# A change to a kernel

A Trainium2 kernel in raw Bass. Each change is traced through the code before it is run; then its result is given, and at the end why.

## The inputs

From the reference program:

~~~python
D_MODEL = 1024
BATCH = 1
SEQ = 512
DEPTH = 2
GRID_W = 64
CTX_LEN = 256
CHUNK = GRID_W
N_EVEN = (DEPTH + 1) // 2
N_ODD = DEPTH // 2
EPS = 1e-6
GDN_HEADS = 4
GDN_DK = 128
GDN_DV = 128
GDN_QK = GDN_HEADS * GDN_DK
GDN_V = GDN_HEADS * GDN_DV
SHORT_CONV = 3
GLA_HEADS = 4
GLA_DK = 64
GLA_DV = 128
GLA_QK = GLA_HEADS * GLA_DK
GLA_V = GLA_HEADS * GLA_DV
GLA_GATE_RANK = 16
GLA_GATE_TAU = 16.0
AB_SIZES = (GDN_QK, GDN_QK, GDN_V, GDN_V, 2 * GDN_HEADS, 2 * GDN_HEADS, GLA_QK, GLA_QK, GLA_V, GLA_V, 2 * GLA_GATE_RANK)
AB_SPLITS = tuple(sum(AB_SIZES[: i + 1]) for i in range(len(AB_SIZES) - 1))
AB_WIDTH = sum(AB_SIZES)
MIX_WIDTH = GDN_V + GLA_V
HY_ORDER = 2
HY_SHORT = 3
HY_EMB = 33
HY_BANDS = (HY_EMB - 1) // 2
HY_HIDDEN = 64
HY_MIN_DECAY = math.log(1e-2) / 1.5
HY_MAX_DECAY = math.log(1e-2) / 0.3
HY_SHIFT = 0.05
D_FF = -(-8 * D_MODEL // (3 * 256)) * 256
D_FF_2 = 2816
FFN_RES_SCALE = 0.5
RMS_EPS = 1e-6
PLE_DIM = 256
QBLK = 128
A_HEADS = 8
B_HEADS = 8
def setup_inputs(seed=0):
    out = dict(first_inputs(seed))
    for name, value in second_inputs(seed + 1).items():
        if name != "x":
            out[name + "_2"] = value
    return out
def setup_inputs(seed=0):
    import zlib
    import numpy as np
    out = dict(_drawn_inputs(seed))
    spreads = {}
    factors = {'c_ctx': 3.422,
     'norm1_w': 6.455,
     'norm2_w': 6.483,
     'gdn_norm_w': 8.0,
     'gla_gate_b': 8.0,
     'gla_norm_w': 8.0,
     'hy_pos_b1': 3.112,
     'hy_freq': 8.0,
     'ple_norm_2': 200.0,
     'ev_sinks_2': 18.161,
     'ev_cq_norm_2': 8.0,
     'ev_ckv_norm_2': 6.489,
     'ffb_norm_2': 8.0,
     'od_b_f_2': 22.44,
     'od_w_in_2': 5.12,
     'od_w_out_2': 5.211}
    for name, (base, spread) in spreads.items():
        noise = np.random.default_rng([zlib.crc32(name.encode()), seed]).standard_normal(out[name].shape)
        drawn = base * np.exp(spread * noise) if base else spread * noise
        out[name] = jnp.asarray(drawn.astype(out[name].dtype))
    for name, factor in factors.items():
        out[name] = (out[name] * factor).astype(out[name].dtype)
    return out
~~~

## The kernel

This version passes the check below. Parts that the changes do not touch are left out, as marked.

~~~python
import math
import numpy as np
import concourse.bass as bass
from concourse import mybir
from concourse.alu_op_type import AluOpType as ALU
F32 = mybir.dt.float32
F32R = mybir.dt.float32r
I32 = mybir.dt.int32
ACT = mybir.ActivationFunctionType
AX = mybir.AxisListType
D = 1024
L = 512
# ... lines 13 to 17 left out
K = 1024
BASE = 16512
R0 = 82 * K
# ... lines 21 to 43 left out
    def put(self, name, *keys, n=1):
        s = self.sem(name)
        self.count[name] += n
        self.newest = (name, self.count[name])
        for key in keys:
            assert key not in self.value, key
            self.value[key] = self.newest
        return s, n
# ... lines 52 to 54 left out
    def at(self, key):
        if key in self.value:
            name, v = self.value[key]
        elif self.known:
            name, v = self.known[key]
        else:
            name, v = "unknown", 1
        return self.sem(name), v
    def now(self):
        name, v = self.newest
        return self.sems[name], v
# ... lines 66 to 68 left out
        self.held, self.turn, self.bank = {}, {}, {}
# ... lines 70 to 73 left out
        before = self.held.get(i)
        self.held[i] = group
        assert group not in self.bank, group
        self.bank[group] = i
        return self.psum[i], before
    def of(self, group):
        return self.psum[self.bank[group] if group in self.bank else self.known.get(group, 0)]
# ... lines 81 to 88 left out
    def add(self, key, name, lead, r0, nk, c0, ncols, split=True):
        c = Chunk(len(self.list), len(self.split) if split else None, (name, lead), r0, nk, c0, ncols)
        self.list.append(c)
        if split:
            self.split.append(c)
        assert key not in self.by, key
        self.by[key] = c
# ... lines 96 to 113 left out
        ("a1", "ffa_w_gate_up_2", "ffa_w_gate_up_2", FF, "ffa_w_down_2", (1,)),
        ("b1", "ffb_w_gate_up_2", "ffb_w_gate_up_2", FF, "ffb_w_down_2", (1,)))
LATE = {"n5": ("ffa", 0), "n7": ("ffb", 0), "n8": ("ple", 0), "n9": ("ffa", 1), "n11": ("ffb", 1), "n12": ("ple", 1),
        "n6": ("mix", 0), "n10": ("mix", 1)}
EARLY = ("n1", "n2", "n3", "n13")
# ... lines 119 to 124 stand in the diff
    def mod(upto):
        x = done[0]
        if x < upto:
            i, cc = MODS[x]
            W.add(("mod", x), "mod_w", (i,), 0, 8, cc * 256, 256, False)
            done[0] += 1
    def lin(st, name, kt, c0, ncols, upto=0):
        for cc in range(0, ncols, 256):
# ... lines 133 to 135 left out
    def ffn(i):
        st, wg, wu, uoff, wd, lead = FFNS[i]
        for part, c0, nch in FFN_PARTS:
# ... lines 139 to 141 left out
            for cc in range(4):
                if (st[0], part, cc) == ("b", 1, 2):
                    W.add(("pu" + st[1], 0), "ple_w_proj_2", lead, 0, 2, 0, D, False)
                if (st, part, cc) == ("a1", 1, 2):
# ... lines 146 to 152 stand in the diff
    mod(MODS_PROJ)
    mod(MODS_PROJ)
    W.bar()
    lin("z0", "ab_w_in", 8, 1536, 512)
# ... lines 157 to 179 left out
        for cc in range(4):
            W.add(("pg%d" % li, cc), "ple_w_gate_2", (li,), 0, 8, cc * 256, 256)
    return W
class Kern:
    def __init__(self, nc, I, out, known_events, known_banks):
        self.nc, self.I, self.out = nc, I, out
        self.ev = Events(nc, known_events)
        self.psum = [nc.alloc_psum_tensor(f"ps{i}", [128, 512], F32) for i in range(8)]
        self.bk = Banks(self.psum, known_banks)
        self.W = weights_in_order()
        self.named = {}
        sb = self.sb
        self.pk = sb("pk", [128, PKW], 0)
        self.ident = sb("ident", [128, 128], 4 * K)
        self.ones = sb("ones", [128, 128], 4 * K + 512)
        self.onesD = sb("onesD", [128, 128], 5 * K)
        self.cols = sb("cols", [128, 512], 5 * K + 512)
# ... lines 197 to 200 left out
        self.rstd = sb("rstd", [128, L], 80 * K)
        self.sq = [sb(f"sq{i}", [128, 512], R0 + (118 + 2 * i) * K) for i in range(3)]
        self.X = self.two("X", 0)
        self.X2 = self.two("X2", 82 * K)
        self.X7 = self.two("X7", 0, 8, LT)
# ... lines 206 to 208 left out
        self.eps = self.cols[:, 446:447]
        self.eps2 = self.cols[:, 447:448]
        self.gain5 = self.cols[:, 448:456]
        self.root5 = self.cols[:, 456:464]
        self.rcol = self.cols[:, 465:469]
        self.spare = self.cols[:, 469:470]
        cols = self.cols
        self.cs = cols[:, 0:16].rearrange("p (k w) -> p k w", w=2)
        self.mv = [cols[:, 16 + 96 * i:112 + 96 * i].rearrange("p (m w) -> p m w", w=2) for i in range(2)]
    def sb(self, name, shape, off, dt=F32):
        n = self.named[name] = self.named.get(name, -1) + 1
        return self.nc.alloc_sbuf_tensor_at(f"{name}_{n}" if n else name, shape, dt, offset=BASE + off)
# ... lines 221 to 223 left out
    def col(self, name, i=0, n=1, rows=128):
        o = PK[name][0]
        return self.pk[0:rows, o + i:o + i + n]
# ... lines 227 to 244 left out
    def A(self, i, j):
        base = 208 + 32 * i + 8 * j
        return lambda m: self.cols[:, base + m:base + m + 1]
    def M(self, i, j, w=0):
        return lambda m: self.mv[i][:, 8 * j + m, w:w + 1]
    def wcol(self, name, i):
        return lambda m: self.col(name, i * 8 + m)
def room(k, pe, group, among=ALL7):
    ps, before = k.bk.take(group, among)
    if before is not None:
        pe.wait_ge(*k.ev.at(("out",) + before))
    return ps
# ... lines 257 to 272 left out
def split_lo(k, dve, n):
    c = k.W.split[n]
    dve.wait_ge(*k.ev.at(("hi", n)))
    dve.tensor_tensor(k.part(k.wlo, c), k.raw(c), k.part(k.whi, c).bitcast(F32), ALU.subtract).then_inc(
# ... lines 277 to 286 left out
def quarter_lo(k, dve, n, q):
    c = k.W.split[n]
    dve.wait_ge(*k.ev.at(("hi quarter", n, q)))
    dve.tensor_tensor(quarter(k.part(k.wlo, c), q), quarter(k.raw(c), q), quarter(k.part(k.whi, c), q).bitcast(F32),
                      ALU.subtract).then_inc(*k.ev.put("dve_wlo", *([("lo", n), ("raw free", c.j)] if q == 3 else [])))
# ... lines 292 to 303 left out
def tr(k, pe, o, a):
    n = a.shape[0]
    return pe.transpose(o, a, k.ident[0:n, 0:n])
# ... lines 307 to 316 left out
    for st, m, key, s, M, ends in blocks:
# ... lines 318 to 320 left out
    for kk in range(kt):
        for x in xkeys(kk):
            pe.wait_ge(*k.ev.at(x))
        for st, m, key, s, M, ends in blocks:
# ... lines 325 to 334 left out
        for m, key, s, M, ends in blocks[:together] if after is not None else ():
            after(m, ends)
    for m, key, s, M, ends in blocks[together:]:
# ... lines 338 to 342 left out
        for t0, n in widths:
# ... lines 344 to 376 left out
def square_act(k, act, tag, i, src, n=L, made=None):
# ... lines 378 to 380 left out
    act.activation(k.sq[i % 3][0:src.shape[0], 0:n], src, ACT.Square).then_inc(*k.ev.put("act_sq", ("sq", tag, i)))
def sum_pe(k, pe, tag, i, last, ps, lhs, n=L):
    pe.wait_ge(*k.ev.at(("sq", tag, i)))
    pe.matmul(ps[:, 0:n], lhs[:, :], k.sq[i % 3][:, 0:n], start=i == 0, stop=i == last).then_inc(
        *k.ev.put("pe_sum", ("summed", tag, i)))
def std_act(k, act, tag, last, ps, dst, n=L):
    act.wait_ge(*k.ev.at(("summed", tag, last)))
    act.activation(dst, ps[:, 0:n], ACT.Sqrt, bias=k.eps2 if tag == "n5" else k.eps).then_inc(*k.ev.put("act_std", ("std", tag), ("out", "sum", tag)))
def rstd_dve(k, dve, tag, dst):
    dve.wait_ge(*k.ev.at(("std", tag)))
    dve.reciprocal(dst, dst).then_inc(*k.ev.put("dve_rstd", ("rstd", tag)))
def apply_act(k, act, tag, nk, n, B, X, x0=0, between=None):
    for i in range(nk):
        if between is not None:
            between(i)
        act.wait_ge(*k.ev.at(("xt", tag, i)))
        hi, src = X[0][:, i, x0:x0 + n], k.sq[i % 3][:, 0:n]
        if B is None:
            act.activation(hi, src, ACT.Copy).then_inc(*k.ev.put("act_x", ("xhi", tag, i)))
        else:
            act.activation(hi, src, ACT.Identity, bias=B(i)).then_inc(*k.ev.put("act_x", ("xhi", tag, i)))
def apply_dve(k, dve, tag, src, nk, n, rs, A, B, X, x0=0, between=None):
    def low(i):
        hi, lo, xt = X[0][:, i, x0:x0 + n].bitcast(F32), X[1][:, i, x0:x0 + n], k.sq[i % 3][:, 0:n]
        dve.wait_ge(*k.ev.at(("xhi", tag, i)))
        if B is None:
            dve.tensor_tensor(lo, xt, hi, ALU.subtract).then_inc(*k.ev.put("dve_x", ("x", tag, i)))
        else:
            dve.scalar_tensor_tensor(lo, xt, B(i), hi, ALU.add, ALU.subtract).then_inc(*k.ev.put("dve_x", ("x", tag, i)))
    for i in range(nk):
        if between is not None:
            between(i)
        if i == 0:
            dve.wait_ge(*k.ev.at(("rstd", tag)))
        elif i >= 3:
            dve.wait_ge(*k.ev.at(("x", tag, i - 3)))
        dve.scalar_tensor_tensor(k.sq[i % 3][:, 0:n], src(i), A(i), rs, ALU.mult, ALU.mult).then_inc(
            *k.ev.put("dve_xt", ("xt", tag, i), *rs_done(k, tag, i == nk - 1)))
        if i > 0:
            low(i - 1)
    low(nk - 1)
def early_sq_act(k, act, tag, m):
# ... lines 423 to 425 left out
    act.activation(k.sq[m % 2][:, :], k.h[:, m, :], ACT.Square).then_inc(*k.ev.put("act_sq", ("sq", tag, m)))
def early_pool(k, pool, tag):
    acc = k.sq[2][:, :]
    for m in range(1, pool_squares(tag)):
        pool.wait_ge(*k.ev.at(("sq", tag, m)))
        if m > 1:
            pool.wait_ge(*k.ev.at(("sqsum", tag, m - 1)))
        pool.tensor_tensor(acc, k.sq[0][:, :] if m == 1 else acc, k.sq[m % 2][:, :], ALU.add).then_inc(
# ... lines 434 to 440 left out
        ps = k.bk.of(("busy", tag))
    else:
        ps = room(k, pe, ("busy", tag))
# ... lines 444 to 446 left out
        ins = pe.matmul(ps[:, :], w[:, 0:128], w[:, 0:512], start=True, stop=True)
# ... lines 448 to 450 left out
    ps, n = k.psum[NB], pool_squares(tag)
# ... lines 452 to 460 left out
def spread_pe(k, pe, tag):
    if tag in NEXT_CHUNK:
        keep_busy_pe(k, pe, tag, 2, False)
    ps = room(k, pe, ("rs", tag))
    pe.wait_ge(*k.ev.at(("rcol", tag)))
    for t in range(4):
        ins = pe.matmul(ps[:, t * 128:t * 128 + 128], k.rcol[:, t:t + 1].to_broadcast([128, 128]), k.ident[:, :], start=True,
                        stop=True)
    ins.then_inc(*k.ev.put("pe_sum", ("rstd", tag)))
# ... lines 470 to 472 left out
    ps = k.psum[NB]
    pe.wait_ge(*k.ev.at(("sqsum", tag, 7)))
    for t in range(4):
        ins = pe.matmul(ps[:, t:t + 1], k.sq[2][:, t * 128:t * 128 + 128], k.onesD[:, 0:1], start=t == 0, stop=t == 3)
    ins.then_inc(*k.ev.put("pe_sum", ("summed", tag, 7)))
def late_rs_act(k, act, tag):
    act.wait_ge(*k.ev.at(("rstd", tag)))
    act.activation(k.rstd[:, :], k.bk.of(("rs", tag))[:, :], ACT.Copy).then_inc(
        *k.ev.put("act_std", ("rs copy", tag), ("out", "rs", tag)))
def h_norm_act(k, act, tag):
    if tag in COMPACT:
        act.wait_ge(*k.ev.at(("summed", tag, 7)))
        act.activation(k.rcol, k.psum[NB][:, 0:4], ACT.Sqrt, bias=k.eps).then_inc(*k.ev.put("act_std", ("std", tag)))
# ... lines 486 to 497 left out
def h_apply_act(k, act, tag, B, between=None):
    apply_act(k, act, tag, 8, L, B, k.X, between=between)
def h_apply_dve(k, dve, tag, A, B, between=None):
# ... lines 501 to 512 left out
def gained_act(k, act, tag, m):
    act.wait_ge(*k.ev.at(("h", tag, m)))
    act.activation(gained_x(k, tag)[0][:, m, :], k.h[:, m, :], ACT.Copy, scale=late_gain(k, tag, m)).then_inc(
# ... lines 516 to 518 left out
    act.activation(k.sq[m % 2][:, :], k.h[:, m, :], ACT.Square, scale=k.root5[:, m:m + 1] if tag == "n5" else 1.0).then_inc(
        *k.ev.put("act_sq", ("sq", tag, m)))
def gained_dve(k, dve, tag, m):
    X = gained_x(k, tag)
    dve.wait_ge(*k.ev.at(("xhi", tag, m)))
    dve.scalar_tensor_tensor(X[1][:, m, :], k.h[:, m, :], late_gain(k, tag, m), X[0][:, m, :].bitcast(F32), ALU.mult,
                             ALU.subtract).then_inc(*k.ev.put("dve_x", ("x", tag, m)))
def gained_pool(k, pool, tag):
    acc = k.sq[2][:, :]
    for m in range(1, 8):
        pool.wait_ge(*k.ev.at(("sq", tag, m)))
        if m > 1:
            pool.wait_ge(*k.ev.at(("sqsum", tag, m - 1)))
        pool.tensor_tensor(acc, k.sq[0][:, :] if m == 1 else acc, k.sq[m % 2][:, :], ALU.add).then_inc(
            *k.ev.put("pool_sq", ("sqsum", tag, m)))
def gained_sum_pe(k, pe, tag):
    pe.wait_ge(*k.ev.at(("sqsum", tag, 7)))
    pe.matmul(k.psum[NB][:, :], k.onesD[:, :], k.sq[2][:, :], start=True, stop=True).then_inc(
        *k.ev.put("pe_sum", ("summed", tag, 7)))
def own_norm_pool(k, pool):
    ev, tmp, acc = k.ev, k.sq[0][:, :], k.sq[1][:, :]
# ... lines 540 to 547 left out
def own_norm_pe(k, pe):
    pe.wait_ge(*k.ev.at(("std", "n5")))
    pe.wait_ge(*k.ev.at(("own sum", 7)))
    pe.matmul(k.psum[NB][:, :], k.onesD[:, :], k.sq[1][:, :], start=True, stop=True).then_inc(
        *k.ev.put("pe_sum", ("summed", "n4", 7)))
def own_norm_dve(k, dve, c):
    if c == 2:
        rstd_dve(k, dve, "n4", k.sq[0][:, :])
    for i in {3: (0, 1, 2), 4: (3, 4, 5), 5: (6, 7)}.get(c, ()):
        if i == 0:
            dve.wait_ge(*k.ev.at(("rstd", "n4")))
        dve.scalar_tensor_tensor(k.h[:, i, :], k.h[:, i, :], k.col("fin1", i), k.sq[0][:, :], ALU.mult, ALU.mult).then_inc(
            *k.ev.put("dve_h"))
def scaled_residual_dve(k, dve, group, tag, m, gate, ps, tmp):
    dve.wait_ge(*k.ev.at(("mm",) + group))
    dve.wait_ge(*k.ev.now())
    dve.tensor_tensor(tmp, ps[:, :], k.rstd[:, :], ALU.mult).then_inc(*k.ev.put("dve_h", ("out",) + group))
# ... lines 565 to 567 left out
def outlin_pe(k, pe, st, tag, X, xkeys, step=None, first=0, stops=()):
    def after(m, ends):
        if step is not None and m in stops:
            step()
    lin_pe(k, pe, st, keys_of(st, D), 8, X, xkeys, after=after, first=first)
    if tag in EARLY:
        early_pe(k, pe, tag)
def root_table(k, act):
    act.activation(k.spare, k.eps, ACT.Sqrt)
def outlin_act(k, act, st, tag):
    for m, key, s, M, ends in groups(k, keys_of(st, D)):
# ... lines 579 to 589 left out
def outlin_dve(k, dve, st, tag, gate, step=None):
    for m, key, s, M, ends in groups(k, keys_of(st, D)):
        last = m == 5 and step is not None
# ... lines 593 to 599 left out
        if m == 7 and step is not None:
# ... lines 601 to 604 left out
            next_lo(k, dve, key)
        if ends and m < 7 and step is not None:
            step()
def start_mem(k):
    k.ctxT = k.sb("ctxT", [128, 8, LC], R0 + 64 * K)
# ... lines 610 to 616 stand in the diff
    for j in range(NR):
        load_chunk(k, sp, j)
    sp.dma_start(k.h[:, :, :], k.I["xT"].rearrange("(k p) t -> p k t", p=128)).then_inc(
        *ev.put("d_x", ("in", "x"), n=16))
    sp.dma_start(k.ident[:, :], k.I["ident"]).then_inc(*ev.put("d_ident", ("in", "ident"), n=16))
    for j in range(NR, 9):
        load_chunk(k, sp, j)
    sp.dma_start(k.ctxT[:, :, :], k.I["ctxT"].rearrange("(k p) t -> p k t", p=128)).then_inc(
        *ev.put("d_ctx", ("in", "ctx"), n=16))
# ... lines 626 to 650 stand in the diff
    pe.wait_ge(*k.ev.at(("squares", "nc")))
    for t in range(2):
        ins = pe.matmul(ps[:, t:t + 1], k.sqc[:, 0, t * 128:t * 128 + 128], k.onesD[:, 0:1], start=True, stop=True)
    ins.then_inc(*k.ev.put("pe_sum", ("summed", "nc", 7)))
def ctx_spread_pe(k, pe):
    ps = room(k, pe, ("rs", "nc"), (5,))
    pe.wait_ge(*k.ev.at(("rcol", "nc")))
    for t in range(2):
        ins = pe.matmul(ps[:, t * 128:t * 128 + 128], k.rcol[:, t:t + 1].to_broadcast([128, 128]), k.ident[:, :], start=True,
                        stop=True)
    ins.then_inc(*k.ev.put("pe_sum", ("rstd", "nc")))
def start_act(k, act):
# ... lines 663 to 686 stand in the diff
    apply_act(k, act, "nc", 8, LC, k.M(0, 0, 1), k.X7, L)
def khalf(x, g):
    return x.rearrange("p (g c) -> p g c", g=2)[:, g, :]
def split_half_hi(k, act, g):
    c = k.W.split[0]
    act.wait_ge(*k.ev.at(("raw", c.j)))
    act.activation(khalf(k.part(k.whi, c), g), khalf(k.raw(c), g), ACT.Copy).then_inc(
        *k.ev.put("act_whi", ("hi half", g)))
def split_half_lo(k, dve, g):
    c = k.W.split[0]
# ... lines 697 to 734 stand in the diff
    dve.memset(k.eps2, EPS * EPS)
    dve.memset(k.ones[:, :], 1.0)
    dve.memset(k.onesD[:, :], 1.0 / D).then_inc(*ev.put("dve_const", "consts"))
    for a in k.pad:
# ... lines 739 to 741 left out
    dve.memset(k.cols[:, 430:445], 0.0).then_inc(*ev.put("dve_proj"))
    dve.wait_ge(*ev.now())
    dve.memset(k.cols[:, 437:438], 1.0).then_inc(*ev.put("dve_proj", "e8"))
    dve.wait_ge(*ev.at(("in", "pk")))
    dve.tensor_tensor(k.gain5, k.col("fin1", 0, 8), k.col("ffa", 0, 8), ALU.mult)
    dve.tensor_tensor(k.root5, k.col("fin1", 0, 8), k.col("fin1", 0, 8), ALU.mult).then_inc(*ev.put("dve_mod", "gain5"))
    def mod_out(cc):
# ... lines 749 to 786 stand in the diff
    k.macc1 = k.sb("macc", [128, 256], R0 + 112 * K)
    k.mslot = [k.sb("mslot", [128, 8, 256], R0 + (88 + 8 * i) * K) for i in range(3)]
def macc_of(k, x):
    return k.macc_proj[max(0, x + 4 - MODS_PROJ)] if x < MODS_PROJ else k.macc1
# ... lines 791 to 798 left out
    i, cc = MODS[x]
    src = k.I["mod_w"][i][:, cc * 256:cc * 256 + 256].rearrange("(k p) c -> p k c", p=128)
    sp.dma_start(k.mslot[x % 3][:, :, :], src).then_inc(*k.ev.put(f"d_mod{x % 3}", ("mod raw", x), n=16))
def mod_fin_pe(k, pe, x):
    ps = room(k, pe, ("modf", x), AB5 if x < 6 else ALL7)
    pe.wait_ge(*k.ev.at(("macc", x)))
    for s in range(2):
        ins = pe.matmul(ps[:, s:s + 1], macc_of(k, x)[:, s * 128:s * 128 + 128], k.ones[:, 0:1], start=True, stop=True)
    ins.then_inc(*k.ev.put("pe_mod", ("mm", "modf", x)))
def mod_fin_dve(k, dve, x):
    i, cc = MODS[x]
    dve.wait_ge(*k.ev.at(("mm", "modf", x)))
    dve.tensor_tensor(k.mv[i][:, 2 * cc:2 * cc + 2, 0], k.bk.of(("modf", x))[:, 0:2], k.col("modb", 48 * i + 2 * cc, 2),
                      ALU.add).then_inc(*k.ev.put("dve_mod", ("out", "modf", x)))
# ... lines 813 to 823 left out
def mod_sum_dve(k, dve, x):
    (raw, there), acc = mod_slot(k, x), macc_of(k, x)[:, :]
    dve.wait_ge(*k.ev.at(there))
    dve.tensor_scalar(acc, raw[:, 0, :], k.cs[:, 0, 0:1], None, ALU.mult).then_inc(*k.ev.put("dve_mod"))
    for kk in range(1, 8):
        dve.wait_ge(*k.ev.now())
        ins = dve.scalar_tensor_tensor(acc, raw[:, kk, :], k.cs[:, kk, 0:1], acc, ALU.mult, ALU.add)
        ins.then_inc(*k.ev.put("dve_mod", *([("macc", x)] if kk == 7 else [])))
    if x < MODS_PROJ:
        k.ev.also(("raw free", k.W[("mod", x)].j))
def mod_gain(k, dve, i, j, x):
    name, sc = (("n1", 8), ("n1", 8), ("n2", 32))[j]
    base = 208 + 32 * i + 8 * j
    dve.wait_ge(*k.ev.at(("out", "modf", x)))
    dve.scalar_tensor_tensor(k.cols[:, base:base + 8], k.mv[i][:, sc:sc + 8, 0], 1.0, k.col(name, 8 * i, 8), ALU.add,
                             ALU.mult).then_inc(*k.ev.put("dve_mod", ("A", i, j)))
class Steps:
    def __init__(self, step, lo, hi, end=None, first=True):
        self.step, self.x, self.lo, self.hi, self.end, self.first = step, lo, lo, hi, end, first
# ... lines 843 to 874 left out
def late_pe(k, pe, m):
    buf = k.pad[m % 2]
    if m < 8:
        for d0, c0, n in qk_parts(m):
            pe.wait_ge(*k.ev.at(("sqn", m, d0)))
            ps = k.psum[5 if d0 == 0 else 6]
            ins = pe.matmul(ps[0:8, 0:n], k.cols[:, 437 - m:445 - m], buf[:, d0:d0 + n],
                            start=m == 0 or (d0 > 0 and m == 4), stop=m == 7)
        ins.then_inc(*k.ev.put("pe_late", ("late", m)))
    else:
        for t0, c0, n in V_PARTS:
            ps = room(k, pe, ("vt", m, t0), AB5)
            pe.wait_ge(*k.ev.at(("silu", m)))
            for j in range(n):
                ins = tr(k, pe, ps[:, j * 128:j * 128 + 128], buf[:, c0 + j * 128:c0 + j * 128 + 128])
            ins.then_inc(*k.ev.put("pe_late", ("mm", "vt", m, t0), *([("late", m)] if t0 else [])))
def scale_pe(k, pe, m):
    for t0, n in ((0, L), (L, LC))[0:1 if m < 4 else 2]:
        ps = room(k, pe, ("qkn", m, t0), AB5)
# ... lines 894 to 896 left out
        pe.matmul(ps[:, 0:n], k.ident[0:8, m:m + 1].to_broadcast([8, 128]), k.ss[:, t0:t0 + n], start=True,
# ... lines 898 to 900 left out
    for t0, n in ((0, L), (L, LC))[0:1 if m < 4 else 2]:
# ... lines 902 to 905 left out
def proj_pe(k, pe):
# ... lines 907 to 923 left out
    for t0, n in W2:
        for m in range(2):
            room(k, pe, ("qkv", m, t0), AB5)
        if t0:
            ctx_spread_pe(k, pe)
# ... lines 929 to 934 stand in the diff
            for m in range(2):
                o = slice(m * 128, m * 128 + 128)
                ins = mm3(pe, k.bk.of(("qkv", m, t0))[:, 0:n], wh[:, kk, o], wl[:, kk, o], k.X7[0][:, kk, t0:t0 + n],
                          k.X7[1][:, kk, t0:t0 + n], kk == 0, kk == 7)
# ... lines 939 to 941 left out
    lin_pe(k, pe, "qkv", keys_of("qkv", 1536), 8, k.X7, lambda kk: (), W2, AB5, after, first=2)
# ... lines 943 to 947 left out
    lin_pe(k, pe, "glx", keys_of("glx", 64), 8, k.X7, lambda kk: (), W2, after=side)
    late_pe(k, pe, 11)
    lin_pe(k, pe, "lq", keys_of("lq", 256), 8, k.X7, lambda kk: (), after=side)
    gates_pe(k, pe)
    la_pe(k, pe, 0)
    lin_pe(k, pe, "lk", keys_of("lk", 256), 8, k.X7, lambda kk: (), W2, after=side)
# ... lines 954 to 960 left out
    lintok_pe(k, pe, "lv", keys_of("lv", 512), 8, k.X7, 6, after=behind)
    k.ev.also(("end", "proj", "pe"))
LA_TILES = ((4, 5, 0), (3, 1, 2))
def gates_pe(k, pe):
    ev = k.ev
    ps = room(k, pe, ("gab cols",))
    for t0, n in W2:
        pe.wait_ge(*ev.at(("out", "glx", 0, t0)))
    for t in range(6):
        ins = tr(k, pe, ps[:, t * 16:t * 16 + 16], k.gab[:, tok(t)])
    ins.then_inc(*ev.put("pe_prep", ("mm", "gab cols")))
# ... lines 972 to 975 left out
        ps = room(k, pe, ("la", t))
# ... lines 977 to 981 left out
    ps = room(k, pe, ("cc",))[:, 0:96].rearrange("p (f d t h) -> p f d t h", f=2, d=2, t=6)
# ... lines 983 to 986 left out
def gates_exp_act(k, act):
    ev = k.ev
# ... lines 989 to 991 left out
    act.activation(k.bx[:, :, :], pv[:, :, 8:16], ACT.Exp, scale=-1.0).then_inc(*ev.put("act_prep", "bx0", ("out", "gab cols")))
    act.wait_ge(*ev.at("gx1"))
    act.activation(k.spl, k.spl, ACT.Exp, scale=-1.0).then_inc(*ev.put("act_prep", "spl exp"))
def gates_ln_act(k, act):
    act.wait_ge(*k.ev.at("spl exp"))
    act.activation(k.spl, k.spl, ACT.Ln, bias=1.0).then_inc(*k.ev.put("act_prep", "gx2"))
def la_exp_act(k, act, b):
    for i, t in enumerate(LA_TILES[b]):
        act.wait_ge(*k.ev.at(("la abs", t)))
        act.activation(k.lae[i][:, :], k.lae[i][:, :], ACT.Exp, scale=-1.0).then_inc(*k.ev.put("act_prep", ("la exp", t)))
def la_ln_act(k, act, b):
    for i, t in enumerate(LA_TILES[b]):
        act.wait_ge(*k.ev.at(("la exp", t)))
        act.activation(k.lae[i][:, :], k.lae[i][:, :], ACT.Ln, bias=1.0).then_inc(*k.ev.put("act_prep", ("la ln", t)))
def cc_act(k, act):
    act.wait_ge(*k.ev.at(("mm", "cc")))
    ps = k.bk.of(("cc",))[:, 0:96].rearrange("p (f d t h) -> p f d t h", f=2, d=2, t=6)
# ... lines 1009 to 1012 left out
def gates_abs_dve(k, dve):
    ev = k.ev
    dve.wait_ge(*ev.at(("mm", "gab cols")))
# ... lines 1016 to 1023 left out
    ev = k.ev
# ... lines 1025 to 1043 left out
def la_dve(k, dve, b):
    for i, t in enumerate(LA_TILES[b]):
        dve.wait_ge(*k.ev.at(("la ln", t)))
        dve.scalar_tensor_tensor(k.lax[i][:, :], k.lax[i][:, :], 0.0, k.lae[i][:, :], ALU.min, ALU.subtract).then_inc(
# ... lines 1048 to 1051 left out
        ins = dve.tensor_tensor(k.cc[:, 4, d], k.cc[:, 2, d], k.bx[:, :, 4 * d:4 * d + 4], ALU.mult)
# ... lines 1053 to 1067 left out
def proj_act(k, act):
    ev = k.ev
    for m, key, s, M, ends in groups(k, keys_of("qkv", 1536)):
# ... lines 1071 to 1077 left out
        for t0, n in W2:
# ... lines 1079 to 1086 left out
        if m < 8:
# ... lines 1088 to 1092 left out
            for d0, c0, n in qk_parts(m):
                act.wait_ge(*ev.at(("silu", m)))
                act.activation(buf[:, d0:d0 + n], dst[:, d0:d0 + n], ACT.Square).then_inc(
# ... lines 1096 to 1098 left out
        if m == 8:
            for t0, n in ((0, L), (L, LC)):
                act.wait_ge(*ev.at(("ss+", t0)))
                act.activation(k.ss[:, t0:t0 + n], k.ss[:, t0:t0 + n], ACT.Sqrt).then_inc(
# ... lines 1103 to 1106 left out
        for m, key, s, M, ends in groups(k, keys_of(st, n)):
# ... lines 1108 to 1130 left out
    for t0, c0, n in V_PARTS:
# ... lines 1132 to 1140 left out
def plain_act(k, act, st, m, M):
    for t0, n in plain_widths(st):
        act.wait_ge(*k.ev.at(("mm", st, m, t0)))
        act.activation(plain_of(k, st, m, M)[:, t0:t0 + n], k.bk.of((st, m, t0))[0:M, 0:n], ACT.Copy, scale=plain_scale(st)).then_inc(
            *k.ev.put("act_proj", ("out", st, m, t0)))
def plain_dve(k, dve, st, m, M):
    for t0, n in plain_widths(st):
        dve.wait_ge(*k.ev.at(("mm", st, m, t0)))
        dve.tensor_scalar(plain_of(k, st, m, M)[:, t0:t0 + n], k.bk.of((st, m, t0))[0:M, 0:n], plain_scale(st), None, ALU.mult).then_inc(
            *k.ev.put("dve_proj", ("out", st, m, t0)))
def glx_dve(k, dve):
    for t0, n in W2:
# ... lines 1153 to 1156 left out
    ev, buf = k.ev, k.pad[m % 2]
# ... lines 1158 to 1172 left out
    ev = k.ev
# ... lines 1174 to 1181 left out
    for m, key, s, M, ends in groups(k, keys_of("qkv", 1536)):
# ... lines 1183 to 1208 left out
        for m, key, s, M, ends in groups(k, keys_of(st, n)):
# ... lines 1210 to 1311 left out
    k.cc = k.sb("cc", [128, 5, 2, 6, 4], R0 + 107 * K)
# ... lines 1313 to 1349 left out
    ev = k.ev
# ... lines 1351 to 1359 left out
    ev, put, t = k.ev, k.ev.put, TTS[d][j]
# ... lines 1361 to 1370 left out
        ps = bank("eR")
# ... lines 1372 to 1374 left out
        ps = bank("kk")
        both(ps, lambda hh: k.kT[:, h0 + hh, tok(t)], lambda hh: k.kT[:, h0 + hh, tok(t)]).then_inc(*put(sig, ("mm", "kk") + me))
    elif s == "at":
        ps = bank("at")
        both(ps, lambda hh: k.kT[:, h0 + hh, tok(t)], lambda hh: k.qT[:, h0 + hh, tok(t)]).then_inc(*put(sig, ("mm", "at") + me))
    elif s == "NT":
        ps = bank("NT")
# ... lines 1382 to 1386 left out
        ps = bank("BT")
        pe.wait_ge(*ev.at(("BT",) + me))
        pe.wait_ge(*ev.at(("X",) + me))
        ins = both(ps, lambda hh: k.BT[:, d, h0 + hh], lambda hh: X[:, hh])
# ... lines 1391 to 1396 left out
        ps = bank("X")
# ... lines 1398 to 1402 left out
        ps = bank("kt")
# ... lines 1404 to 1407 left out
        ps = bank("u0")
# ... lines 1409 to 1413 left out
        ps = bank("u")
# ... lines 1415 to 1423 left out
        ps = bank("S")
# ... lines 1425 to 1427 left out
        ps = bank("o")
# ... lines 1429 to 1439 left out
    ev, put = k.ev, k.ev.put
# ... lines 1441 to 1448 left out
        ps = room(k, pe, ("bc", j), RING6)
# ... lines 1450 to 1455 left out
        ps = room(k, pe, ("kd", j), RING6)
# ... lines 1457 to 1473 left out
        ps = room(k, pe, ("kv", j, c, d), KV)
# ... lines 1475 to 1484 left out
        ps = room(k, pe, ("lo", j, d), RING6)
# ... lines 1486 to 1499 left out
    ev = k.ev
# ... lines 1501 to 1509 left out
def gdn_step_act(k, act, d, hp, j, s, part):
    ev, put, t = k.ev, k.ev.put, TTS[d][j]
# ... lines 1512 to 1528 left out
    elif s == "E":
        act.wait_ge(*ev.at(("eR",) + me))
        act.activation(k.N_[:, d, hs], k.N_[:, d, hs], ACT.Exp, scale=-1.0).then_inc(*put(sig, ("NE",) + me))
        if j >= 2:
            act.activation(k.atg[:, d, hs], k.atg[:, d, hs], ACT.Exp, scale=-1.0).then_inc(*put(sig, ("aE",) + me))
# ... lines 1534 to 1549 left out
def gla_step_act(k, act, j, s):
    ev, put = k.ev, k.ev.put
# ... lines 1552 to 1555 left out
    elif s == "lbc":
# ... lines 1557 to 1559 left out
        act.activation(k.bcs[:, :], k.bk.of(("bc", j))[:, :], ACT.Copy, scale=1.0 / 16.0).then_inc(*put("act_gla", ("bcs", j), ("out", "bc", j)))
    elif s == "lkd":
# ... lines 1562 to 1564 left out
        act.activation(k.kdt[:, :], k.bk.of(("kd", j))[:, :], ACT.Exp, scale=1.0 / 16.0).then_inc(*put("act_gla", ("kdx", j), ("out", "kd", j)))
# ... lines 1566 to 1571 left out
    elif s == "ldf":
# ... lines 1573 to 1576 left out
        act.activation(k.ek[:, :], k.dif[:, :], ACT.Exp, scale=-1.0).then_inc(*put("act_gla", ("ek", j)))
def gdn_dve(k, dve):
    ev = k.ev
# ... lines 1580 to 1593 left out
def gdn_step_dve(k, dve, d, hp, j, s, part, made):
    ev, put, t = k.ev, k.ev.put, TTS[d][j]
# ... lines 1596 to 1607 left out
            ins = dve.scalar_tensor_tensor(k.N_[:, d, h0 + hh], ps("kk")[:, hh * 128:hh * 128 + 128], bd[:, hh:hh + 1],
                                           k.N_[:, d, h0 + hh], ALU.mult, ALU.mult)
# ... lines 1610 to 1613 left out
        dve.tensor_tensor(k.atg[:, d, hs], b2(ps("at")[:, :]), k.atg[:, d, hs], ALU.mult).then_inc(
            *put(sig, ("at",) + me, ("out", "at") + me))
    elif s == "Xn":
        dve.wait_ge(*mm("X"))
        o = XX[:, 0 if part < 4 else 1]
        dve.tensor_tensor(o, o, b2(ps("X")), ALU.subtract).then_inc(
# ... lines 1620 to 1626 left out
    elif s == "u":
# ... lines 1628 to 1633 left out
        dve.tensor_tensor(k.ub[d][hp][part][rs], k.UK[d][hp][rs, 0], b2(ps("u")[rs, :]), ALU.subtract).then_inc(
# ... lines 1635 to 1640 left out
                                           ps("S")[:, hh * 128:hh * 128 + 128], ALU.mult, ALU.add)
# ... lines 1642 to 1650 left out
    ev, put = k.ev, k.ev.put
# ... lines 1652 to 1705 left out
        ps = k.bk.of(("kv", j, c, d))
# ... lines 1707 to 1711 left out
    ev = k.ev
# ... lines 1713 to 1722 left out
    put = k.ev.put
# ... lines 1724 to 1733 left out
def gdn_step_pool(k, pool, d, hp, j, s, part):
    ev, put, t = k.ev, k.ev.put, TTS[d][j]
# ... lines 1736 to 1748 left out
    elif s == "X":
# ... lines 1750 to 1752 left out
        pool.tensor_tensor(X, X, over2(k.ident[:, :]), ALU.add).then_inc(*put(sig, ("X", d, hp, j, 0)))
# ... lines 1754 to 1773 left out
        for m, key, s, M, ends in groups(k, keys_of(st, 512)):
# ... lines 1775 to 1789 left out
    ps = room(k, pe, ("busy", name))
    for i in range(n):
        ins = pe.matmul(ps[:, :], k.ident[:, :], k.h[:, i, :], start=True, stop=True)
# ... lines 1793 to 1797 left out
    for kk in range(8):
# ... lines 1799 to 1808 left out
    ev = k.ev
    ends_of(k, pe, "gdn", ("act", "dve", "pool"))
    ps = room(k, pe, ("sum", "hn"))
# ... lines 1812 to 1844 left out
def ab_act(k, act):
    ev = k.ev
# ... lines 1847 to 1852 left out
    def between(i):
        if i == 0:
            square(0)
            square(1)
        elif i < 3:
            square(i + 1)
        elif i < 5:
            z0_half_act(k, act, i - 3)
# ... lines 1861 to 1881 left out
def ab_dve(k, dve):
    ev = k.ev
# ... lines 1884 to 1887 left out
    def between(i):
        if i in (4, 6):
            z0_half_dve(k, dve, i // 2 - 2)
# ... lines 1891 to 1895 left out
    def low(y):
        dve.wait_ge(*ev.at(("yhi", y)))
        dve.tensor_tensor(k.Y[1][:, y, :], k.gtmp[y % 4][:, :], k.Y[0][:, y, :].bitcast(F32), ALU.subtract).then_inc(
            *ev.put("dve_gate", ("y", y)))
# ... lines 1900 to 1920 left out
def ffn_pe(k, pe, i, norm, tag, step=None):
    st, ev = FFNS[i][0], k.ev
# ... lines 1923 to 2755 left out
def even_act(k, act):
# ... lines 2757 to 2777 left out
    for x, i, _, i2, i3 in w_turns():
        if i is not None:
# ... lines 2780 to 2783 left out
            for e in range(2):
                ins = act.activation(k.wE[:, i % 3, e, 256 - n:257], k.wP[:, i % 4, e, 256 - n:257], ACT.Exp,
                                     bias=wx(k, i, 2)[:, e:e + 1], accum_out=wx(k, i, 4)[:, e:e + 1])
# ... lines 2787 to 3103 left out
def odd_act(k, act):
# ... lines 3105 to 3113 left out
    for st, dst, scale in (("fq", k.qs, 0.125), ("fk", k.ks, 1.0)):
        for m in range(8):
# ... lines 3116 to 3120 left out
            if (st, m) == ("fq", 5):
                act.wait_ge(*ev.at(("mm", "negc")))
                act.activation(k.negc[:, :, :], k.bk.of(("negc",))[:, 0:64].rearrange("p (t h) -> p t h", t=4), ACT.Copy,
                               scale=-1.0).then_inc(*ev.put("act_odd", "negc", ("out", "negc")))
# ... lines 3125 to 3129 left out
    for i in range(4):
        for t in range(4):
# ... lines 3132 to 3134 left out
            act.activation(k.fv[t][:, 2 * i:2 * i + 2, :].rearrange("p n (b c) -> p n b c", b=3)[:, :, 0:3:2, :],
                           k.bk.of(("fv", i, t))[:, 0:256].rearrange("p (n b c) -> p n b c", n=2, b=2), ACT.Copy,
                           scale=k.rcol[:, t:t + 1]).then_inc(*ev.put("act_odd", ("out", "fv", i, t)))
    next_hi(k, act, ("fv", 768))
    for i, (p, kb) in enumerate(FOX2):
        for e in range(2):
# ... lines 3141 to 3144 left out
            act.activation(k.fpt[(2 * i + e) % 8][:, 0:n], k.bk.of(("p2", p, kb, e))[:, 0:n], ACT.Exp,
                           bias=k.negc[:, kb, hh:hh + 1]).then_inc(*ev.put("act_odd", ("fpt", i, e), ("out", "p2", p, kb, e)))
# ... lines 3147 to 3606 left out
def col(a):
    a = np.asarray(a)
    a = a.reshape(-1, 128)
    return a.T
# ... lines 3611 to 3613 left out
    def put(name, a, rows=128):
        o, n = PK[name]
        pk[0:rows, o:o + n] = a
# ... lines 3617 to 3685 left out
~~~

## The check

Each version is built for the chip and then run in the instruction-level simulator with its race detector on. The run must end, and the outputs must be finite and agree with the reference within bounds. A version can fail by a data race, a semaphore race, a deadlock, NaN or inf, wrong values, a read of memory that it has not written, or a refusal by the build. The simulator fills memory that was never written with NaN and refuses most reads of bytes that still belong to an earlier tile.

## Change 1, to the kernel above

~~~diff
--- before.py
+++ after.py
@@ -119,6 +119,8 @@
 COMPACT = EARLY + ("n6", "n10")
 FFN_PARTS = ((0, 0, 6), (1, 6, 5))
 EV_PARTS = (("cq", 768, 256), ("ckv", 1024, 128), ("krx", 0, 128), ("ak", 512, 128), ("aq", 0, 512), ("av", 640, 128))
+START_ORDER = (0, 4, 1, 5, 2, 6, 3, 7)
+START_BANKS, START_COLS = (3, 4, 5, 6), (2,)
 def weights_in_order():
     W = Weights()
     done = [0]
@@ -146,7 +148,7 @@
                     W.add(("fl", 0), "od_w_in_2", (0,), 0, 8, 3072, 16, False)
                 for q in range(2):
                     W.add((st, "d", part, cc, q), wd, lead, (c0 * 2 + q * nch) * 128, nch, cc * 256, 256)
-    for cc in range(8):
+    for cc in START_ORDER:
         W.add(("mod0", cc), "mod_w", (0,), 0, 8, cc * 256, 256, False)
     for st, c0, ncols in AB_PARTS:
         lin(st, "glx" if st == "glx" else "ab_w_in", 8, c0, ncols, MODS_PROJ)
@@ -610,7 +612,6 @@
     k.mrow = k.sb("mrow", [2, 2048], R0 + 72 * K)
     k.sqx = k.sb("sqx", [128, 8, L], R0 + 48 * K)
     k.sqc = k.sb("sqc", [128, 8, LC], R0 + 84 * K)
-    k.xr = k.sb("xr", [128, 8, L], R0 + 92 * K)
 def start_sp(k, sp):
     ev = k.ev
     sp.dma_start(k.pk[:, :], k.I["pk"]).then_inc(*ev.put("d_pk", ("in", "pk"), n=16))
@@ -626,25 +627,34 @@
 def start_pe(k, pe):
     ev = k.ev
     pe.wait_ge(*ev.at("cs"))
-    for cc in range(8):
+    for n, cc in enumerate(START_ORDER):
         c = k.W[("mod0", cc)]
-        ps = room(k, pe, ("mod0", cc))
+        ps = room(k, pe, ("mod0", cc), START_BANKS)
+        if n == 4:
+            room(k, pe, ("mod0 cols",), START_COLS)
         pe.wait_ge(*ev.at(("raw", c.j)))
         for kk in range(8):
+            if (n, kk) == (4, 3):
+                pe.wait_ge(*ev.at(("in", "ident")))
+                start_cols_pe(k, pe, 0)
+                start_cols_pe(k, pe, 1)
+            if (n, kk) == (6, 3):
+                start_cols_pe(k, pe, 2)
             ins = pe.matmul(ps[0:2, 0:256], k.cs[:, kk, :], k.raw3(c)[:, kk, :], start=kk == 0, stop=kk == 7)
         ins.then_inc(*ev.put("pe_mod", ("mm", "mod0", cc), ("raw free", c.j)))
-        if cc == 4:
+        if n == 3:
             pe.wait_ge(*ev.at(("squares", "n0")))
             pe.matmul(k.psum[NB][:, :], k.onesD[:, :], k.sqx[:, 0, :], start=True, stop=True).then_inc(
                 *ev.put("pe_sum", ("summed", "n0", 7)))
-    ps = room(k, pe, ("mod0 cols",))
-    o = ps[:, 0:32].rearrange("p (m w) -> p m w", w=2)
-    pe.wait_ge(*ev.at(("in", "ident")))
-    for m in range(16):
-        if m % 2 == 0:
-            pe.wait_ge(*ev.at(("out", "mod0", m // 2)))
-        ins = tr(k, pe, o[:, m, :], k.mrow[0:2, m * 128:m * 128 + 128])
-    ins.then_inc(*ev.put("pe_mod", ("mm", "mod0 cols")))
+def start_cols_pe(k, pe, a):
+    o = k.bk.of(("mod0 cols",))[:, 0:32].rearrange("p (m w) -> p m w", w=2)
+    if a > 1:
+        pe.wait_ge(*k.ev.at(("cols read", a - 1)))
+    for cc in (a, 4 + a):
+        pe.wait_ge(*k.ev.at(("out", "mod0", cc)))
+        for m in (2 * cc, 2 * cc + 1):
+            ins = tr(k, pe, o[:, m, :], k.mrow[0:2, m * 128:m * 128 + 128])
+    ins.then_inc(*k.ev.put("pe_mod", ("mm", "mod0 cols", a)))
 def ctx_norm_pe(k, pe):
     ps = k.psum[NB]
     pe.wait_ge(*k.ev.at(("std", "n0")))
@@ -663,24 +673,24 @@
     ev = k.ev
     act.wait_ge(*ev.at(("in", "pk")))
     act.activation(k.cols[:, 0:16], k.col("cc", 0, 16), ACT.Silu).then_inc(*ev.put("act_cs", "cs"))
+    act.wait_ge(*ev.at("consts"))
+    act.wait_ge(*ev.at("gain5"))
+    act.activation(k.root5, k.root5, ACT.Sqrt, bias=k.eps).then_inc(*ev.put("act_cs", "root5"))
     act.wait_ge(*ev.at(("in", "x")))
     for i in range(2):
         act.activation(k.sqx[:, 4 * i:4 * i + 4, :], k.h[:, 4 * i:4 * i + 4, :], ACT.Square).then_inc(
             *ev.put("act_sq", ("sq", "n0", i)))
-    act.wait_ge(*ev.at("consts"))
     std_act(k, act, "n0", 7, k.psum[NB], k.rstd[:, :])
-    act.wait_ge(*ev.at("gain5"))
-    act.activation(k.root5, k.root5, ACT.Sqrt, bias=k.eps).then_inc(*ev.put("act_cs", "root5"))
-    for g in range(2):
-        split_half_hi(k, act, g)
-    for i in range(4):
-        start_hi(k, act, i)
-    act.wait_ge(*ev.at(("in", "ctx")))
-    for g in range(2):
-        act.activation(k.sqc[:, 4 * g:4 * g + 4, :], k.ctxT[:, 4 * g:4 * g + 4, :], ACT.Square).then_inc(
-            *ev.put("act_sq", ("sq", "nc", g)))
-    for i in range(4, 8):
-        start_hi(k, act, i)
+    def between(i):
+        if i == 5:
+            for g in range(2):
+                split_half_hi(k, act, g)
+        if i == 6:
+            act.wait_ge(*ev.at(("in", "ctx")))
+            for g in range(2):
+                act.activation(k.sqc[:, 4 * g:4 * g + 4, :], k.ctxT[:, 4 * g:4 * g + 4, :], ACT.Square).then_inc(
+                    *ev.put("act_sq", ("sq", "nc", g)))
+    apply_act(k, act, "n0", 8, L, k.M(0, 0), k.X7, between=between)
     split_hi(k, act, 1)
     act.wait_ge(*ev.at(("summed", "nc", 7)))
     act.activation(k.rcol[:, 0:2], k.psum[NB][:, 0:2], ACT.Sqrt, bias=k.eps).then_inc(*ev.put("act_std", ("std", "nc")))
@@ -697,38 +707,25 @@
     dve.wait_ge(*k.ev.at(("hi half", g)))
     dve.tensor_tensor(khalf(k.part(k.wlo, c), g), khalf(k.raw(c), g), khalf(k.part(k.whi, c), g).bitcast(F32),
                       ALU.subtract).then_inc(*k.ev.put("dve_wlo", ("lo half", g), *([("lo", 0), ("raw free", c.j)] if g else [])))
-def start_hi(k, act, i):
-    if i == 0:
-        act.wait_ge(*k.ev.at(("A", 0, 1)))
-    act.wait_ge(*k.ev.at(("xr", "n0", i // 2)))
-    act.activation(k.X7[0][:, i, 0:L], k.xr[:, i, :], ACT.Identity, bias=k.M(0, 0)(i), scale=k.A(0, 0)(i)).then_inc(
-        *k.ev.put("act_x", ("xhi", "n0", i)))
-def start_lo(k, dve):
-    def ctx_add(n):
-        if n == 4:
-            dve.wait_ge(*k.ev.at(("sq", "nc", 1)))
-        if 0 < n < 4:
+def ctx_add(k, dve):
+    dve.wait_ge(*k.ev.at(("sq", "nc", 1)))
+    for n in (4, 2, 1):
+        if n < 4:
             dve.wait_ge(*k.ev.at(("ctx added", 2 * n)))
-        if n:
-            dve.tensor_tensor(k.sqc[:, 0:n, :], k.sqc[:, 0:n, :], k.sqc[:, n:2 * n, :], ALU.add).then_inc(
-                *k.ev.put("dve_sq", ("ctx added", n), *([("squares", "nc")] if n == 1 else [])))
-    def low(i):
-        dve.wait_ge(*k.ev.at(("xhi", "n0", i)))
-        dve.wait_ge(*k.ev.at(("xt", "n0", i)))
-        dve.tensor_tensor(k.X7[1][:, i, 0:L], k.sq[i % 3][:, :], k.X7[0][:, i, 0:L].bitcast(F32), ALU.subtract).then_inc(
-            *k.ev.put("dve_x", ("x", "n0", i)))
-    for i in range(8):
-        if i >= 3:
-            dve.wait_ge(*k.ev.at(("x", "n0", i - 3)))
-        dve.tensor_scalar(k.sq[i % 3][:, :], k.xr[:, i, :], k.A(0, 0)(i), k.M(0, 0)(i), ALU.mult, ALU.add).then_inc(
-            *k.ev.put("dve_xt", ("xt", "n0", i)))
-        if i > 0:
-            low(i - 1)
-        if i == 2:
-            split_half_lo(k, dve, 1)
-        if i >= 4:
-            ctx_add(8 >> (i - 3))
-    low(7)
+        dve.tensor_tensor(k.sqc[:, 0:n, :], k.sqc[:, 0:n, :], k.sqc[:, n:2 * n, :], ALU.add).then_inc(
+            *k.ev.put("dve_sq", ("ctx added", n), *([("squares", "nc")] if n == 1 else [])))
+def start_cols_dve(k, dve, a):
+    ev = k.ev
+    dve.wait_ge(*ev.at(("mm", "mod0 cols", max(1, a))))
+    o = k.bk.of(("mod0 cols",))[:, 0:32].rearrange("p (m w) -> p m w", w=2)
+    for m in (2 * a, 8 + 2 * a):
+        dve.tensor_tensor(k.mv[0][:, m:m + 2, :], o[:, m:m + 2, :], k.col("modb", m, 2).unsqueeze(2).to_broadcast([128, 2, 2]),
+                          ALU.add).then_inc(*ev.put("dve_mod", *([("cols read", a)] if m >= 8 else []), *([("out", "mod0 cols")] if m == 14 else [])))
+    dve.wait_ge(*ev.now())
+    for w in range(2):
+        o = 208 + 8 * w + 2 * a
+        dve.scalar_tensor_tensor(k.cols[:, o:o + 2], k.mv[0][:, 8 + 2 * a:10 + 2 * a, w], 1.0, k.col("n1", 2 * a, 2), ALU.add,
+                                 ALU.mult).then_inc(*ev.put("dve_mod", ("A", 0, w, a)))
 def start_dve(k, dve):
     ev = k.ev
     dve.memset(k.eps, EPS)
@@ -749,38 +746,43 @@
         dve.wait_ge(*ev.at(("mm", "mod0", cc)))
         dve.tensor_copy(k.mrow[0:2, cc * 256:cc * 256 + 256], k.bk.of(("mod0", cc))[0:2, 0:256]).then_inc(
             *ev.put("dve_mod", ("out", "mod0", cc)))
-    for cc in range(3):
-        mod_out(cc)
-    dve.wait_ge(*ev.at(("sq", "n0", 1)))
-    for n in (4, 2, 1):
-        dve.tensor_tensor(k.sqx[:, 0:n, :], k.sqx[:, 0:n, :], k.sqx[:, n:2 * n, :], ALU.add).then_inc(
-            *ev.put("dve_sq", *([("squares", "n0")] if n == 1 else [])))
+    for n in range(3):
+        mod_out(START_ORDER[n])
+    def add(o, n, step):
+        dve.tensor_tensor(k.sqx[:, o:o + n, :], k.sqx[:, o:o + n, :], k.sqx[:, o + step:o + step + n, :], ALU.add).then_inc(
+            *ev.put("dve_sq", *([("squares", "n0")] if step == 4 else [])))
         dve.wait_ge(*ev.now())
-    mod_out(3)
+    for g in range(2):
+        dve.wait_ge(*ev.at(("sq", "n0", g)))
+        add(4 * g, 2, 2)
+        add(4 * g, 1, 1)
+    add(0, 1, 4)
+    mod_out(START_ORDER[3])
     rstd_dve(k, dve, "n0", k.rstd[:, :])
-    mod_out(4)
-    dve.wait_ge(*ev.at(("rstd", "n0")))
-    for i in range(4):
-        dve.tensor_tensor(k.xr[:, 2 * i:2 * i + 2, :], k.h[:, 2 * i:2 * i + 2, :],
-                          k.rstd[:, :].unsqueeze(1).to_broadcast([128, 2, L]), ALU.mult).then_inc(
-            *ev.put("dve_sq", ("xr", "n0", i)))
-    for cc in (5, 6, 7):
-        mod_out(cc)
-    dve.wait_ge(*ev.at(("mm", "mod0 cols")))
-    o = k.bk.of(("mod0 cols",))[:, 0:32].rearrange("p (m w) -> p m w", w=2)
-    dve.tensor_tensor(k.mv[0][:, 0:16, :], o, k.col("modb", 0, 16).unsqueeze(2).to_broadcast([128, 16, 2]),
-                      ALU.add).then_inc(*ev.put("dve_mod", ("out", "mod0 cols")))
-    dve.wait_ge(*ev.now())
-    for w in range(2):
-        dve.scalar_tensor_tensor(k.cols[:, 208 + 8 * w:216 + 8 * w], k.mv[0][:, 8:16, w], 1.0, k.col("n1", 0, 8), ALU.add,
-                                 ALU.mult).then_inc(*ev.put("dve_mod", ("A", 0, w)))
-    split_half_lo(k, dve, 0)
-    dve.wait_ge(*ev.at(("A", 0, 1)))
-    start_lo(k, dve)
+    mod_out(START_ORDER[4])
+    start_cols_dve(k, dve, 0)
+    start_cols_dve(k, dve, 1)
+    def between(i):
+        if i == 2:
+            mod_out(START_ORDER[5])
+        if i == 4:
+            mod_out(START_ORDER[6])
+            start_cols_dve(k, dve, 2)
+        if i == 5:
+            split_half_lo(k, dve, 0)
+            mod_out(START_ORDER[7])
+        if i == 6:
+            split_half_lo(k, dve, 1)
+            start_cols_dve(k, dve, 3)
+        if i % 2 == 0:
+            dve.wait_ge(*ev.at(("A", 0, 0, i // 2)))
+    apply_dve(k, dve, "n0", lambda i: k.h[:, i, :], 8, L, k.rstd[:, :], k.A(0, 0), k.M(0, 0), k.X7, between=between)
+    ctx_add(k, dve)
     split_lo(k, dve, 1)
     dve.wait_ge(*ev.at(("std", "nc")))
     dve.reciprocal(k.rcol[:, 0:2], k.rcol[:, 0:2]).then_inc(*ev.put("dve_rstd", ("rcol", "nc")))
     dve.wait_ge(*ev.at(("x", "n0", 7)))
+    dve.wait_ge(*ev.at(("A", 0, 1, 3)))
     apply_dve(k, dve, "nc", lambda i: k.ctxT[:, i, :], 8, LC, k.bk.of(("rs", "nc"))[:, 0:LC], k.A(0, 1), k.M(0, 0, 1), k.X7, L)
 def mod_mem(k):
     k.macc_proj = [k.sb("macc", [128, 256], o) for o in (R0 + 124 * K, R0 + 122 * K + 512, R0 + 124 * K, R0 + 114 * K)]
@@ -929,6 +931,8 @@
         for kk in range(8):
             if (t0, kk) == (0, 7):
                 ctx_norm_pe(k, pe)
+            if (t0, kk) == (0, 2):
+                start_cols_pe(k, pe, 3)
             pe.wait_ge(*k.ev.at(("x", "n0" if t0 == 0 else "nc", kk)))
             if (t0, kk) == (0, 4):
                 pe.wait_ge(*k.ev.at(("lo", c.n)))
~~~

### Trace

1. Hunks in order.
- START_ORDER, START_BANKS (3,4,5,6) and START_COLS (2,) are added. The `mod0` weight chunks are listed in the order 0,4,1,5,2,6,3,7.
- The `xr` buffer is dropped.
- `start_pe` moves `mod0` to banks 3-6 and the column transposes to bank 2. The transposes are split into `start_cols_pe` a=0..3, with a=3 inside `proj_pe`.
- `start_act` does root5 first and calls `apply_act` for n0, with the half splits and context squares in `between`.
- `start_hi` and `start_lo` go; `ctx_add` and `start_cols_dve` arrive.
- `start_dve` reduces the squares in another order and calls `apply_dve` with a `between`. The nc step waits on `("A", 0, 1, 3)`.

2. Banks for `mod0`. Turns n=0..7 take 3,4,5,6,3,4,5,6, assuming rotation (the body of `take` is left out). At n=4 `room` waits for `("out","mod0",0)`, from DVE `mod_out(START_ORDER[0])`. Turns 5, 6 and 7 wait for the outputs of turns 1, 2 and 3. DVE makes 0..2 first and 3 just before `rstd_dve`, none needing a later PE step. Bank 7 holds only the n0 sum.

3. Sum of squares. ACT squares sqx 0-3, then 4-7. DVE for g=0: `add(0,2,2)` gives 0+=2 and 1+=3, then `add(0,1,1)` gives 0+=1. For g=1 the same at 4. `add(0,1,4)` joins them and, with step==4, alone carries `("squares","n0")`. Each add is followed by `dve.wait_ge(*ev.now())`, closing the same-engine read-after-write hazard the Trainium skill's VectorE page warns of. PE waits for squares after n=3's matmuls, and DVE reaches the adds after mod_out n=2. No cycle.

4. root5 moved ahead. ACT waits for `consts` and `gain5`; DVE makes `consts` with no wait and `gain5` after only the pk load. `std_act` reads `k.eps`, covered by the same `consts` wait. The act_cs order is cs, then root5, on one engine.

5. Columns a=0,1 at (n,kk)=(4,3). Inputs are cc 0,4 then 1,5, that is turns 0..3, all copied before DVE waits for turn 4. PE writes m=0,1,8,9,2,3,10,11. Could DVE read bank 2 during a=1's writes? `("mm","mod0 cols", max(1, a))` makes a=0 wait for the second group too, so no collision. Bank 3's open accumulation for n=4 keeps its bits: by the PSUM page of the Trainium skill a start clears only its own bank.

6. Column a=2 at (6,3). PE waits for `("cols read",1)`, attached to DVE's second add of a=1 (m=10), the last bank read of that group. It then waits for outputs of cc 2 (turn 4) and cc 6 (turn 5). DVE copies turn 5 in `between(2)`, which needs PE n=5 done; that needs nothing from a=2. At i=4 DVE copies turn 6, whose matmul follows a=2, then reads with `mm cols 2`. No cycle.

7. Column a=3. In `proj_pe` at (0,2), PE waits for `("cols read",2)` (DVE i=4), cc 3 (turn 6, i=4) and cc 7 (turn 7, i=5). DVE waits for mm cols 3 in `between(6)`. By then `low(4)` has issued, so PE's waits on x 0 and x 1 are met. The low weight halves come from `split_half_lo(0)` at i=5 and `(1)` at i=6, both before `start_cols_dve(3)`. PE's wait for `("lo", c.n)` stands at kk=4, after a=3. Lines 907 to 923 are left out and nothing is assumed of them.

8. Could the qkv banks of the first pass include bank 2, still waiting for `("out","mod0 cols")`? A cycle would follow, since a=3 comes later on PE. AB5's definition and `take` are not printed. With a turn per `among` tuple starting at its first entry, the first pass has banks 0,1 and the second 2,3. The choice of bank 2 fits that. Second-pass bank 2 waits for `("out","mod0 cols")`, put when m==14, the final read of a=3; bank 3 waits for a turn-4 output. `ctx_spread_pe` on bank 5 waits for turn 6. Nothing printed shows a clash.

9. Values. For a, DVE writes mv columns 2a,2a+1 and 8+2a,9+2a from the matching transposes of cc a and 4+a. After `ev.now()` it writes cols 208+8w+2a, which is what `A(0,w)` reads. Four groups cover 0..7 for shift, scale and both w. The last waits in `between` for i=0,2,4,6 are `("A",0,0,i//2)`, after the group that makes them. For nc, `("A",0,1,3)` is the newest A on the monotone dve_mod, so it covers every earlier group.

10. ACT beside DVE in n0. ACT i waits for xt i; DVE `low(i)` waits for xhi i. ACT's `between(5)` runs before its wait for xt 5, and DVE's `split_half_lo(0)` at i=5 waits for `("hi half",0)`; ACT already has xt 4 to pass. The raw chunk 8 needs an earlier ring slot freed, by PE turns that are not blocked on i=5. `between(6)` on ACT waits only for the ctx DMA. ACT's bias read of mv is ordered: DVE waited for A before issuing xt.

11. sq slots. DVE i=3 rewrites sq[0] after waiting for `("x","n0",0)`, and `low(0)` had waited for ACT's xhi 0. At i=7 sq[1] is freed by x 4. The result h·A·rstd, then +B in both hi and lo, equals the old formula, now without xr. `rs_done` is left out.

12. Context sum. `ctx_add` waits for `("sq","nc",1)`, then n=4,2,1 with waits on `("ctx added",8)`-style predecessors: n=2 waits for key 4, n=1 for key 2. PE at kk=7 waits for squares nc; DVE reaches it after `low(7)`, which needs no PE step from kk=7 on. ACT waits for summed nc only after all n0 work. No cycle.

13. Removed waits. DVE's wait for `("A",0,1)` is replaced by the per-group waits. Reads of h by DVE are covered by `("sq","n0",g)`, whose ACT op waited for x. ctxT reads by DVE follow `sq nc 1`. mrow is now read later, until a=3; any ACT output of qkv follows PE matmuls issued after those transposes, and MATMULs complete in order. Offsets of other tiles over 72-80 K are not printed.

14. Weighing: no step ends in a fault. The riskiest new access is the transpose group a=3 in bank 2, split across phases. It is closed by `pe.wait_ge(*k.ev.at(("cols read", a - 1)))` on one side and `("mm","mod0 cols", max(1, a))` on the other. The residual risk is unseen bank rotation and tile offsets. The version is expected to pass.

Verdict before the run: it passes the check (chance of passing: 83 in 100).

### Result

The version passed the check.

## Why change 1 passed

A near version failed with a data race:

~~~text
PsumBankConflict: PSUM bank conflict (core 0): PE WRITE(ps2) and the earlier DVE READ(ps2) both use PSUM bank 2, partitions 0-31, and nothing orders them: the earlier instruction is DVE instruction #31 and engine PE is only synchronized with DVE instructions through #25.
Prior Instruction I-21811 : DVE TensorTensor out=[dt.float32@cols_53_set+36:[[512, 128], [1, 4]]] in=[dt.float32@ps2_set+20:[[512, 128], [1, 4]], dt.float32@pk_49_set+26:[[894, 128], [1, 2], [0, 2]]] op=AluOpType.add  update:S[dve_mod]++1
[cut]
~~~

From that version to this one:

~~~diff
--- before.py
+++ after.py
@@ -649,4 +649,6 @@
 def start_cols_pe(k, pe, a):
     o = k.bk.of(("mod0 cols",))[:, 0:32].rearrange("p (m w) -> p m w", w=2)
+    if a > 1:
+        pe.wait_ge(*k.ev.at(("cols read", a - 1)))
     for cc in (a, 4 + a):
         pe.wait_ge(*k.ev.at(("out", "mod0", cc)))
@@ -715,9 +717,9 @@
 def start_cols_dve(k, dve, a):
     ev = k.ev
-    dve.wait_ge(*ev.at(("mm", "mod0 cols", a)))
+    dve.wait_ge(*ev.at(("mm", "mod0 cols", max(1, a))))
     o = k.bk.of(("mod0 cols",))[:, 0:32].rearrange("p (m w) -> p m w", w=2)
     for m in (2 * a, 8 + 2 * a):
         dve.tensor_tensor(k.mv[0][:, m:m + 2, :], o[:, m:m + 2, :], k.col("modb", m, 2).unsqueeze(2).to_broadcast([128, 2, 2]),
-                          ALU.add).then_inc(*ev.put("dve_mod", *([("out", "mod0 cols")] if m == 14 else [])))
+                          ALU.add).then_inc(*ev.put("dve_mod", *([("cols read", a)] if m >= 8 else []), *([("out", "mod0 cols")] if m == 14 else [])))
     dve.wait_ge(*ev.now())
     for w in range(2):
~~~

Bank 2 is the weak place: four groups of PE transposes now write it while DVE reads earlier groups. Different columns do not help, since the Trainium skill's PSUM page counts a collision by bank and 32-partition quadrant, and the message likewise names "PSUM bank 2, partitions 0-31".

The near version ordered group 2 only by `("out", "mod0", cc)`. Its first wait, cc 2, is met by the turn-4 copy. DVE issues that copy before `start_cols_dve(k, dve, 0)`. Counting on from it as #25 gives two adds and two gains for a=0, then the adds at m=2 and m=10, so #31 is the m=10 read. Its operands agree: `ps2_set+20` and `cols_53_set+36` (16 + 20). The PE write is likely group 2's first transpose, m=4; the message does not print it.

Now `pe.wait_ge(*k.ev.at(("cols read", a - 1)))` waits for exactly that m=10 add, and for m=12 before group 3 in `proj_pe`. Groups 0 and 1 are written back to back, and the a=0 reads stand behind both: `max(1, a)` says so, and `mod_out(START_ORDER[4])` before them already waits for turn 4's last matmul, issued after both groups. A version lacking only that second guard was not run.

The trace in hindsight. The forecast was right. Steps 5, 6 and 7 decided it: both new guards were found, and the m=10 add was correctly named as the last read of its group. Step 2's "Bank 7 holds only the n0 sum" is false: `ctx_norm_pe` also takes `k.psum[NB]`, for the context sum. Step 12's phrase "("ctx added",8)-style predecessors" is loose, since no key 8 is waited for and n=4 waits for none; the keys 4 and 2 that the step then names are right. Steps 2 and 8 rested on the unprinted rotation in `take`, step 8 also on the unprinted `AB5`. Step 13 left tile offsets open. The pass settles for the simulator that no clash or cycle arose there; it settles nothing about the chip.

To carry over. When one PSUM result is split into groups that PE writes while another engine reads earlier groups in the same bank and 32-partition quadrant, check both directions: each read behind all writes already free to run, and the first write of every other later group behind the previous group's last read.
